# A change to a kernel

A Trainium2 kernel in Tile for eight cores. Each change is traced through the code before it is run; then its result is given, and at the end why.

## The inputs

From the reference program:

~~~python
D_MODEL = 1024
BATCH = 1
SEQ = 512
DEPTH = 1
N_MEM = 256
RMS_EPS = 1e-6
GN_EPS = 1e-5
ATT_HEADS = 8
ATT_HEAD_DIM = 64
ATT_WIDTH = ATT_HEADS * ATT_HEAD_DIM
ROT_DIM = ATT_HEAD_DIM // 4
ROPE_THETA = 500000.0
DILATED_PATTERNS = ((128, 1), (512, 4), (2048, 16))
RET_HEADS = 4
RET_HEAD_DIM = 128
RET_WIDTH = RET_HEADS * RET_HEAD_DIM
RET_CHUNK = 128
RET_ROPE_THETA = 10000.0
MIX_WIDTH = ATT_WIDTH + RET_WIDTH
IN_PROJ_WIDTH = 3 * ATT_WIDTH + 4 * RET_WIDTH
XATT_HEADS = 4
XATT_HEAD_DIM = D_MODEL // XATT_HEADS
FFN_HIDDEN = -(-(8 * D_MODEL) // (3 * 256)) * 256
kernel_name = "hymba_dilated_retention_hybrid_layer"
_drawn_inputs = setup_float32
def setup_float32(seed: int = 0) -> dict:
    key = jax.random.key(0)
    ks = jax.random.split(key, 20)
    def w(k, shape, fan_in):
        return jax.random.normal(k, shape, jnp.float32) * (fan_in ** -0.5)
    def gain(k, n):
        return 1.0 + 0.05 * jax.random.normal(k, (DEPTH, n), jnp.float32)
    return {
        "x": jax.random.normal(ks[0], (BATCH, SEQ, D_MODEL), jnp.float32),
        "mem": jax.random.normal(ks[1], (BATCH, N_MEM, D_MODEL), jnp.float32),
        "pre_mix_g": gain(ks[2], D_MODEL),
        "post_mix_g": gain(ks[3], D_MODEL),
        "w_in": w(ks[4], (DEPTH, D_MODEL, IN_PROJ_WIDTH), D_MODEL),
        "attn_gn_g": gain(ks[5], ATT_WIDTH),
        "ret_gn_g": gain(ks[6], RET_WIDTH),
        "w_out": w(ks[7], (DEPTH, MIX_WIDTH, D_MODEL), MIX_WIDTH),
        "pre_mem_g": gain(ks[8], D_MODEL),
        "post_mem_g": gain(ks[9], D_MODEL),
        "mem_norm_g": gain(ks[10], D_MODEL),
        "w_q_mem": w(ks[11], (DEPTH, D_MODEL, D_MODEL), D_MODEL),
        "w_kv_mem": w(ks[12], (DEPTH, D_MODEL, 2 * D_MODEL), D_MODEL),
        "w_o_mem": w(ks[13], (DEPTH, D_MODEL, D_MODEL), D_MODEL),
        "pre_ffn_g": gain(ks[14], D_MODEL),
        "post_ffn_g": gain(ks[15], D_MODEL),
        "w_gate_up": w(ks[16], (DEPTH, D_MODEL, 2 * FFN_HIDDEN), D_MODEL),
        "w_down": w(ks[17], (DEPTH, FFN_HIDDEN, D_MODEL), FFN_HIDDEN),
    }
def setup_float32(seed=0):
    import zlib
    import numpy as np
    out = dict(_drawn_inputs(seed))
    spreads = {}
    factors = {'ret_gn_g': 2.731}
    for name, (base, spread) in spreads.items():
        noise = np.random.default_rng([zlib.crc32(name.encode()), seed]).standard_normal(out[name].shape)
        drawn = base * np.exp(spread * noise) if base else spread * noise
        out[name] = __import__('jax').numpy.asarray(drawn.astype(out[name].dtype))
    for name, factor in factors.items():
        out[name] = (out[name] * factor).astype(out[name].dtype)
    return out
def setup_inputs():
    return {k: jnp.asarray(v).astype(jnp.bfloat16) for k, v in setup_float32(0).items()}
~~~

## The kernel

This version passes the check below. Parts that the changes do not touch are left out, as marked.

~~~python
import math
import ml_dtypes
import numpy as np
import concourse.bass as bass
from concourse import mybir
F32 = mybir.dt.float32
BF = mybir.dt.bfloat16
AF = mybir.ActivationFunctionType
OP = mybir.AluOpType
AX = mybir.AxisListType
GROUPS = [list(range(8))]
def input_shard_spec():
    return {"w_down": (None, ("core_a", "core_b", "hbm"), None)}
def _tables():
    p = np.arange(128)
    pos = (np.arange(4)[None, :] * 128 + p[:, None]).astype(np.float64)
    ident = np.eye(128)
    causal = (p[None, :] >= p[:, None]).astype(np.float64)
    inv = 10000.0 ** (-(np.arange(0, 128, 2) / 128.0))
    ang = pos[:, :, None] * inv
    cosr = np.cos(ang).reshape(128, 256)
    sinr = np.sin(ang).reshape(128, 256)
# ... lines 23 to 25 left out
    acos = np.repeat(np.concatenate([ca, ca], -1)[:, :, None, :], 2, axis=2).reshape(128, 128)
    asin = np.repeat(np.concatenate([-sa, sa], -1)[:, :, None, :], 2, axis=2).reshape(128, 128)
    bfa = np.concatenate([acos, asin], 1).astype(ml_dtypes.bfloat16)
# ... lines 29 to 38 left out
def kernel(tc, ins, outs):
    nc = tc.nc
    out = outs[0]
    V, S, G, T = nc.vector, nc.scalar, nc.gpsimd, nc.tensor
    ident_np, bfa_np, bfb_np, amask_np, gam_np = _tables()
    ident_d = nc.inline_tensor(ident_np, name="c_ident")
    bfa_d = nc.inline_tensor(bfa_np, name="c_bfa")
# ... lines 46 to 48 left out
    dma = nc.sync.dma_start
# ... lines 50 to 56 left out
    ET = mybir.EngineType
    with tc.sbuf_pool(name="sb", bufs=1) as sb, tc.sbuf_pool(name="wk", bufs=2) as wk, tc.psum_pool(name="ps", bufs=1) as ps:
        def B(i, shape, dt=F32):
            return ps.tile(shape, dt, tag=f"b{i}", name=f"b{i}")
        yA = sb.tile([128, 8, 64], BF, name="yA")
        GA = sb.tile([128, 8, 8, 128], BF, name="GA")
        VOA = sb.tile([128, 8, 1024], BF, name="VOA")
        hA = [sb.tile([128, 2, 8, 64], BF, name=f"hA{i}") for i in range(4)]
        RA = sb.tile([128, 8, 64], F32, name="RA")
        pA = [sb.tile([128, 8, 256], BF, name=f"pA{i}") for i in range(2)]
        oA = [sb.tile([128, 8, 256], BF, name=f"oA{i}") for i in range(2)]
        every = [yA, GA, VOA, *hA, RA, *pA, *oA]
        with tc.collective(replica_groups=GROUPS, shared_outs=[e[:] for e in every], sems=len(every)) as cc, tc.manual_schedule(engines={ET.PE, ET.Pool, ET.Activation, ET.DVE}):
            def send(i, src, **kw):
                inc = cc.remote_dma_broadcast_einops(every[i][:], src, remote_sem=cc.sems[i], **kw)
                cc.wait_inc(cc.sems[i], inc, acquire=[every[i][:]])
            grow = sb.tile([128, 128], BF, name="grow")
            grow2 = sb.tile([128, 128], BF, name="grow2")
            V.memset(grow[:], 0.0)
            V.memset(grow2[:], 0.0)
            nhalf = sb.tile([128, 8], F32, name="nhalf")
            V.memset(nhalf[:], -0.5)
            ones1 = sb.tile([1, 64], BF, name="ones1")
            V.memset(ones1[:], 1.0)
            warm = sb.tile([128, 512], BF, name="warm")
            V.memset(warm[:], 0.0)
            ident = sb.tile([128, 128], BF, name="ident")
            S.dma_start(out=ident[:], in_=ident_d[:, :])
            S.dma_start(out=grow[0:8, :], in_=ins["pre_mix_g"][0, :].rearrange("(k p) -> k p", p=128))
            x_sb = sb.tile([128, 4, 1024], BF, tag="a8", name="x_sb")
            dma(out=x_sb[:, 0, :], in_=ins["x"][0, 0:128, :])
            for t in range(1, 4):
                dma(out=x_sb[:, t, :], in_=ins["x"][0, t * 128:(t + 1) * 128, :])
            win = ins["w_in"][0].rearrange("(k p) (j c) -> p k j c", p=128, c=512)
            watt = sb.tile([128, 8, 192], BF, tag="d3", name="watt")
            for j in range(3):
                dma(out=watt[:, :, j * 64:(j + 1) * 64], in_=win[:, :, j, bass.ds(c64, 64)])
            bfa = sb.tile([128, 256], BF, name="bfa")
            dma(out=bfa[:], in_=bfa_d[:, :])
            acos = bfa[:, 0:128].rearrange("p (t j f) -> p t j f", t=4, j=2)
            asin = bfa[:, 128:256].rearrange("p (t j f) -> p t j f", t=4, j=2)
            wret = sb.tile([128, 8, 448], BF, tag="c7", name="wret")
            def load_wret(kc):
                ks = slice(kc * 4, kc * 4 + 4)
                dma(out=wret[:, ks, 0:128], in_=win[:, ks, 3, bass.ds(c128, 128)])
                dma(out=wret[:, ks, 128:256], in_=win[:, ks, 4, bass.ds(c128, 128)])
                dma(out=wret[:, ks, 256:320], in_=win[:, ks, 5, bass.ds(c64, 64)])
                dma(out=wret[:, ks, 320:384], in_=win[:, ks, 5, bass.ds(oth64, 64)])
                dma(out=wret[:, ks, 384:448], in_=win[:, ks, 6, bass.ds(c64, 64)])
            load_wret(0)
            amask = sb.tile([128, 512], F32, name="amask")
            dma(out=amask[:], in_=amask_d[:, :])
            load_wret(1)
            mem = sb.tile([128, 1024], BF, tag="e2", name="mem")
            dma(out=mem[:], in_=ins["mem"][0, bass.ds((pid % 2) * 128, 128), :])
            bfb = sb.tile([128, 640], BF, name="bfb")
            dma(out=bfb[:], in_=bfb_d[:, :])
            causal = bfb[:, 0:128]
            cosr = bfb[:, 128:384].rearrange("p (t f) -> p t f", t=4)
            sinr = bfb[:, 384:640].rearrange("p (t f) -> p t f", t=4)
            gam = sb.tile([128, 8], F32, name="gam")
# ... lines 118 to 122 left out
            wkv = sb.tile([128, 8, 512], BF, tag="a8", name="wkv")
# ... lines 124 to 128 left out
            wq = sb.tile([128, 8, 256], BF, name="wq")
# ... lines 130 to 133 left out
            wo = sb.tile([128, 2, 1024], BF, name="wo")
# ... lines 135 to 137 left out
            xown = sb.tile([128, 512], BF, name="xown")
            for n in range(2):
                dma(out=xown[n * 64:(n + 1) * 64, :], in_=ins["x"][0, bass.ds(c64, 64), n * 512:(n + 1) * 512])
            prow = sb.tile([1, 3, 1024], BF, name="prow")
            for i, nme in enumerate(["post_mix_g", "post_mem_g", "post_ffn_g"]):
                dma(out=prow[:, i, :], in_=ins[nme][0:1, :])
            wout = sb.tile([128, 8, 1024], BF, name="wout")
# ... lines 145 to 147 left out
            def rsq(ssum, n, eps, name, w=1):
                v = sb.tile([128, w], F32, name=name + "v")
                r = sb.tile([128, w], F32, name=name)
                V.tensor_scalar(v[:], ssum, 1.0 / n, eps, OP.mult, OP.add)
                G.tensor_tensor(r[:], v[:], nhalf[:, 0:w], OP.pow)
                return r, v
            def fill(n, bank):
                wps = B(bank, [128, 512])
                for _ in range(n):
                    T.matmul(wps[:], warm[:, 0:128], warm[:], start=True, stop=True)
            def gk(i, w):
                return gcol[:, i * 8:(i + 1) * 8].unsqueeze(2).to_broadcast([128, 8, w])
            fill(6, 5)
            gcol = sb.tile([128, 40], F32, name="gcol")
            ss1 = sb.tile([128, 4], F32, name="ss1")
            rstd1 = sb.tile([128, 4], F32, name="rstd1")
            xT = sb.tile([128, 8, 512], BF, tag="b8", name="xT")
            attP = [B(i, [128, 2, 256]) for i in range(2)]
            retP = [B(2 + i, [128, 512]) for i in range(3)]
            def att_proj(t):
                for k in range(8):
                    T.matmul(attP[t // 2][:, t % 2, 0:192], xT[:, k, t * 128:(t + 1) * 128], watt[:, k, :], start=(k == 0), stop=(k == 7))
            def ret_proj(t, ks):
                for k in ks:
                    T.matmul(retP[t][:, 0:448], xT[:, k, t * 128:(t + 1) * 128], wret[:, k, :], start=(k == 0), stop=(k == 7))
            c0, c1 = range(4), range(4, 8)
            gps = B(3, [128, 8], BF)
            T.transpose(gps[:], grow[0:8, :], ident[0:8, 0:8])
            V.tensor_copy(gcol[:, 0:8], gps[:])
            for t in range(4):
                junk = wk.tile([128, 1024], BF, tag="junk", name="junk")
                S.activation(junk[:], x_sb[:, t, :], AF.Square, accum_out=ss1[:, t:t + 1])
                if t == 0:
                    for hh in range(2):
                        xp = B(6 + hh, [128, 4, 128], BF)
                        for k in range(4):
                            T.transpose(xp[:, k, :], x_sb[:, 0, (hh * 4 + k) * 128:(hh * 4 + k + 1) * 128], ident[:])
                        V.tensor_tensor(xT[:, hh * 4:hh * 4 + 4, 0:128], xp[:], gcol[:, hh * 4:hh * 4 + 4].unsqueeze(2).to_broadcast([128, 4, 128]), OP.mult)
                else:
                    xp = B((6, 4, 6, 7)[t], [128, 8, 128], BF)
                    for k in range(8):
                        T.transpose(xp[:, k, :], x_sb[:, t, k * 128:(k + 1) * 128], ident[:])
                    V.tensor_tensor(xT[:, :, t * 128:(t + 1) * 128], xp[:], gk(0, 128), OP.mult)
                if t in (1, 2):
                    fill(2, 5)
                sv = wk.tile([128, 1], F32, name="sv")
                G.tensor_scalar(sv[:], ss1[:, t:t + 1], 1.0 / 1024, 1e-6, OP.mult, OP.add)
                G.tensor_tensor(rstd1[:, t:t + 1], sv[:], nhalf[:, 0:1], OP.pow)
            retP.append(B(5, [128, 512]))
            aqkv = sb.tile([128, 4, 192], BF, name="aqkv")
            for tp in range(2):
                for t in (tp * 2, tp * 2 + 1):
                    att_proj(t)
                for t in (tp * 2, tp * 2 + 1):
                    S.activation(aqkv[:, t, :], attP[tp][:, t % 2, 0:192], AF.Copy, scale=rstd1[:, t:t + 1])
            ret_proj(0, c0)
            ret_proj(1, c0)
            qk8 = aqkv[:, :, 0:128].rearrange("p t (j f) -> p t j f", j=2)
            ta = wk.tile([128, 4, 2, 16], F32, name="ta")
            tb = wk.tile([128, 4, 2, 16], F32, name="tb")
            V.tensor_tensor(ta[:], qk8[:, :, :, 0:16], acos, OP.mult)
            V.tensor_tensor(tb[:, :, :, 0:8], qk8[:, :, :, 8:16], asin[:, :, :, 0:8], OP.mult)
            V.tensor_tensor(tb[:, :, :, 8:16], qk8[:, :, :, 0:8], asin[:, :, :, 8:16], OP.mult)
            V.tensor_tensor(qk8[:, :, :, 0:16], ta[:], tb[:], OP.add)
            aTp = B(6, [128, 4, 128], BF)
            for t in range(4):
                T.transpose(aTp[:, t, :], aqkv[:, t, 0:128], ident[:])
            ret_proj(2, c0)
            ret_proj(3, range(2))
            aqT = sb.tile([64, 512], BF, name="aqT")
            akT = sb.tile([64, 512], BF, name="akT")
            V.tensor_copy(aqT[:], aTp[0:64].rearrange("p t f -> p (t f)"))
            S.copy(akT[:], aTp[64:128].rearrange("p t f -> p (t f)"))
            y_sb = sb.tile([128, 4, 128], BF, name="y_sb")
            amx = sb.tile([128, 4], F32, name="amx")
            anb = sb.tile([128, 4], F32, name="anb")
            al = sb.tile([128, 4], F32, name="al")
            aO = B(7, [128, 4, 64])
            ape, apT = {}, {}
            def att_s(t):
                n = (t + 1) * 128
                asp = B(t % 2, [128, 512])
                T.matmul(asp[:, 0:n], aqT[:, t * 128:(t + 1) * 128], akT[:, 0:n], start=True, stop=True)
                sm = wk.tile([128, 512], F32, tag="sm", name="sm")
                V.tensor_tensor_reduce(sm[:, 0:n], asp[:, 0:n], amask[:, 512 - n:512], 1.0, -3e38, OP.add, OP.max, amx[:, t:t + 1])
                V.tensor_scalar(anb[:, t:t + 1], amx[:, t:t + 1], -0.125, None, OP.mult)
                ape[t] = wk.tile([128, 512], BF, name=f"pe{t % 2}")
                S.activation(ape[t][:, 0:n], sm[:, 0:n], AF.Exp, bias=anb[:, t:t + 1], scale=0.125, accum_out=al[:, t:t + 1])
            def att_t(t0):
                n = 2 * t0 + 3
                pTp = B(6 if t0 == 0 else 1, [128, 7, 128], BF)
                pT = wk.tile([128, 7, 128], BF, name="pT")
                i = 0
                for t in (t0, t0 + 1):
                    for J in range(t + 1):
                        T.transpose(pTp[:, i, :], ape[t][:, J * 128:(J + 1) * 128], ident[:])
                        apT[t, J] = pT[:, i, :]
                        i += 1
                apT[t0] = (pT, pTp, n)
            def att_tc(t0):
                pT, pTp, n = apT[t0]
                (S.copy if t0 else V.tensor_copy)(pT[:, 0:n], pTp[:, 0:n])
            def att_o(t):
                for J in range(t + 1):
                    T.matmul(aO[:, t, :], apT[t, J], aqkv[:, J, 128:192], start=(J == 0), stop=(J == t))
            rsb = sb.tile([128, 4, 448], BF, name="rsb")
            rrot = sb.tile([128, 4, 2, 128], BF, name="rrot")
            rc = [wk.tile([128, 2, 2, 2, 64], BF, name="rc") for _ in range(2)]
            rs = [wk.tile([128, 2, 2, 2, 64], BF, name="rs") for _ in range(2)]
            def ret_ev(t):
                S.activation(rsb[:, t, :], retP[t][:, 0:448], AF.Copy, scale=rstd1[:, t:t + 1])
            def ret_rope(tp):
                t0 = tp * 2
                q4 = rsb[:, t0:t0 + 2, 0:256].rearrange("p t (a f) -> p t a f", a=4)
                cb = cosr[:, t0:t0 + 2, :].unsqueeze(2).to_broadcast([128, 2, 4, 64])
                sbc = sinr[:, t0:t0 + 2, :].unsqueeze(2).to_broadcast([128, 2, 4, 64])
                V.tensor_tensor(rc[tp][:].rearrange("p t j h f -> p t (j h) f"), q4, cb, OP.mult)
                V.tensor_tensor(rs[tp][:].rearrange("p t j h f -> p t (j h) f"), q4, sbc, OP.mult)
                rc4 = rc[tp][:].rearrange("p t j h f -> p (t j) h f")
                rs4 = rs[tp][:].rearrange("p t j h f -> p (t j) h f")
                ro = rrot[:, t0:t0 + 2].rearrange("p t j (h f) -> p (t j) h f", h=2)
                V.tensor_tensor(ro[:, :, 0, :], rc4[:, :, 0, :], rs4[:, :, 1, :], OP.subtract)
                V.tensor_tensor(ro[:, :, 1, :], rc4[:, :, 1, :], rs4[:, :, 0, :], OP.add)
            ssm = sb.tile([128, 1], F32, name="ssm")
            memn = sb.tile([128, 1024], BF, tag="f2", name="memn")
# ... lines 273 to 280 left out
            pair = sb.tile([128, 256], F32, name="pair")
# ... lines 282 to 286 left out
            junk = wk.tile([128, 1024], BF, tag="junk", name="junk")
            V.tensor_tensor_reduce(junk[:], mem[:], mem[:], 1.0, 0.0, OP.mult, OP.add, ssm[:])
            vm = sb.tile([128, 1], F32, name="vm")
            rstm = sb.tile([128, 1], F32, name="rstm")
# ... lines 291 to 301 left out
            rT = [B(2 + j, [128, 4, 128], BF) for j in range(2)]
            def ret_t(tp):
                for t in (tp * 2, tp * 2 + 1):
                    for j in range(2):
                        T.transpose(rT[j][:, t, :], rrot[:, t, j, :], ident[:])
            wqT = sb.tile([128, 2, 1024], BF, name="wqT")
            def wq_t(d, bank):
                wp = B(bank, [128, 8, 128], BF)
                for k in range(8):
                    T.transpose(wp[:, k, :], wq[:, k, d * 128:(d + 1) * 128], ident[:])
                return wp
            def wq_c(wp, d, hh):
                S.copy(wqT[:, d, hh * 512:(hh + 1) * 512], wp[:, hh * 4:hh * 4 + 4, :].rearrange("p k f -> p (k f)"))
            att_t(2)
            att_tc(2)
            rth = sb.tile([128, 4, 64], F32, name="rth")
            S.activation(rth[:], rsb[:, :, 384:448], AF.Tanh, scale=0.5)
            rgs = sb.tile([128, 4, 64], F32, name="rgs")
# ... lines 320 to 328 left out
            memT = sb.tile([128, 8, 128], BF, name="memT")
# ... lines 330 to 333 left out
            asq = wk.tile([128, 4, 64], F32, name="asq")
# ... lines 335 to 338 left out
            rqT = sb.tile([128, 512], BF, name="rqT")
            rkT = sb.tile([128, 512], BF, name="rkT")
# ... lines 341 to 343 left out
            ass = sb.tile([128, 4], F32, name="ass")
            V.tensor_reduce(ass[:], asq[:], AX.X, OP.add)
            al2 = sb.tile([128, 4], F32, name="al2")
            V.scalar_tensor_tensor(al2[:], al[:], 1e-6, al[:], OP.mult, OP.mult)
            av = sb.tile([128, 4], F32, name="av")
            V.scalar_tensor_tensor(av[:], ass[:], 1.0 / 64, al2[:], OP.mult, OP.add)
            ars = sb.tile([128, 4], F32, name="ars")
            G.tensor_tensor(ars[:], av[:], nhalf[:, 0:4], OP.pow)
            rST = sb.tile([128, 4, 512], BF, name="rST")
# ... lines 353 to 360 left out
            kvT = sb.tile([128, 4, 128], BF, name="kvT")
            def kv_mm(d):
                for k in range(8):
                    T.matmul(kvp[:, d, :], wkv[:, k, d * 128:(d + 1) * 128], memT[:, k, :], start=(k == 0), stop=(k == 7))
            wp0 = wq_t(0, 0)
            wq_c(wp0, 0, 0)
            wq_c(wp0, 0, 1)
            rO = [B(b, [128, 2, 128]) for b in (4, 5)]
            rst = sb.tile([128, 4, 6], F32, name="rst")
            rmv = sb.tile([128, 4, 2], F32, name="rmv")
            rve = sb.tile([128, 4], F32, name="rve")
            rrs = sb.tile([128, 4], F32, name="rrs")
            rn = sb.tile([128, 4, 64], F32, name="rn")
# ... lines 374 to 388 left out
            for t in range(4):
                S.activation(y_sb[:, t, 0:64], aO[:, t, :], AF.Copy, scale=ars[:, t:t + 1])
            S.copy(kvT[:, 0:2], kvp[:, 0:2])
            wq_c(wp1, 1, 0)
            wq_c(wp1, 1, 1)
            V.tensor_tensor(y_sb[:, :, 64:128], rn[:], rrs[:].unsqueeze(2).to_broadcast([128, 4, 64]), OP.mult)
            yTp = B(3, [128, 4, 128], BF)
            for t in range(4):
                T.transpose(yTp[:, t, :], y_sb[:, t, :], ident[:])
            yT = sb.tile([128, 512], BF, name="yT")
            V.tensor_scalar(yT[:], yTp[:].rearrange("p t f -> p (t f)"), gcol[:, 32:33], None, OP.mult)
            send(0, yT[:].rearrange("p (s f) -> p s f", s=8), rearrange="R p S f -> S p R f")
            Gm = sb.tile([128, 8, 128], BF, tag="e2", name="Gm")
            gp = [B((2, 0)[hh], [128, 4, 128]) for hh in range(2)]
            for hh in range(2):
                for k in range(4):
                    kk = hh * 4 + k
                    for d in range(2):
                        T.matmul(gp[hh][:, k, :], wqT[:, d, kk * 128:(kk + 1) * 128], kvT[:, d, :], start=(d == 0), stop=(d == 1))
            for k in range(4):
                S.activation(Gm[:, k, :], gp[0][:, k, :], AF.Copy, scale=gcol[:, 16 + k:17 + k])
            V.tensor_tensor(Gm[:, 4:8, :], gp[1][:], gcol[:, 20:24].unsqueeze(2).to_broadcast([128, 4, 128]), OP.mult)
            send(1, Gm[:], repeat="R p k m -> S p k R m")
            kv_mm(2)
            kv_mm(3)
            V.tensor_copy(kvT[:, 2:4], kvp[:, 2:4])
            VOm = sb.tile([128, 1024], BF, tag="f2", name="VOm")
            for hh in range(2):
                vp = B((1, 4)[hh], [128, 512])
                for d in range(2):
                    T.matmul(vp[:], kvT[:, 2 + d, :], wo[:, d, hh * 512:(hh + 1) * 512], start=(d == 0), stop=(d == 1))
                (V.tensor_copy if hh else S.copy)(VOm[:, hh * 512:(hh + 1) * 512], vp[:])
            send(2, VOm[:], repeat="R p c -> S p R c")
            def square_sum(src, w=256):
                jk = wk.tile([128, w], BF, name=f"jk{w}")
                s1 = wk.tile([128, 1], F32, name="s1")
                S.activation(jk[:], src, AF.Square, accum_out=s1[:])
                return s1
            def pair_sum(parts, bank, pr=0):
                tot = B(bank, [128, 1])
                for i, s1 in enumerate(parts):
                    T.matmul(tot[:], pair[:, pr * 128:(pr + 1) * 128], s1[:], start=(i == 0), stop=(i == len(parts) - 1))
                return tot
            def row_mm(banks, groups, lhs, rhs):
                ya = [B(b, [128, 256]) for b in banks]
                for g in groups:
                    for ch in range(2):
                        for r in g:
                            for n in range(2):
                                T.matmul(ya[ch][n * 64:(n + 1) * 64, :], lhs(r), rhs(r, n * 512 + ch * 256), start=(r == groups[0][0]), stop=(r == groups[-1][-1]))
                return ya
            def post_add(ya, i, res, nm, mid):
                tmp = wk.tile([128, 512], F32, tag="sm", name="ptmp")
                xn = sb.tile([128, 512], BF, name=nm)
                sq = [square_sum(ya[0][:])]
                V.tensor_tensor(tmp[:, 0:256], ya[0][:], gpost[:, i, 0:256], OP.mult)
                sq.append(square_sum(ya[1][:]))
                fill(2, 5)
                tot = pair_sum(sq, 6)
                mid()
                rs_, _ = rsq(tot[:], 1024, 1e-6, nm + "r")
                V.tensor_tensor(tmp[:, 256:512], ya[1][:], gpost[:, i, 256:512], OP.mult)
                for ch in range(2):
                    V.scalar_tensor_tensor(xn[:, ch * 256:(ch + 1) * 256], tmp[:, ch * 256:(ch + 1) * 256], rs_[:], res[:, ch * 256:(ch + 1) * 256], OP.mult, OP.add)
                return xn
            gpost = sb.tile([128, 2, 512], BF, name="gpost")
            gpostq = sb.tile([128, 256], BF, name="gpostq")
            def gain(i, bank):
                gq = B(bank, [128, 512])
                for n in range(2):
                    T.matmul(gq[n * 64:(n + 1) * 64, :], ones1[:], prow[:, i, n * 512:(n + 1) * 512], start=True, stop=True)
                S.copy(gpost[:, i, :], gq[:])
            gain(0, 3)
            ya = row_mm((6, 7), [list(range(8))], lambda r: yA[:, r, :], lambda r, c: wout[:, r, c:c + 256])
            gq4 = B(0, [128, 256])
            def gains():
                gain(1, 3)
                for q in range(4):
                    T.matmul(gq4[q * 32:(q + 1) * 32, :], ones1[:, 0:32], prow[:, 2, q * 256:(q + 1) * 256], start=True, stop=True, tile_position=(0, q * 32))
                fill(3, 5)
            x1 = post_add(ya, 0, xown, "x1", gains)
            wgu = sb.tile([128, 8, 2, 352], BF, name="wgu")
            V.tensor_copy(wgu[0:1, 0, 0, 0:1], x1[0:1, 0:1])
            V.tensor_copy(wgu[0:1, 4, 0, 0:1], x1[0:1, 0:1])
            wgu_v = ins["w_gate_up"][0].rearrange("(k p) (j c) -> p k j c", p=128, c=2816)
            for kc in range(2):
                ks = slice(kc * 4, kc * 4 + 4)
                for j in range(2):
                    dma(out=wgu[:, ks, j, :], in_=wgu_v[:, ks, j, bass.ds(c352, 352)])
            x1T = sb.tile([128, 4, 2, 64], BF, name="x1T")
            sq = []
            for i in range(2):
# ... lines 481 to 483 left out
                V.tensor_copy(x1T[:, i * 2:i * 2 + 2], x1Tp[:])
                sq.append(square_sum(x1[:, i * 256:(i + 1) * 256]))
            S.copy(gpostq[:], gq4[:])
            fill(2, 5)
            scp = [B((2, 3)[h], [128, 256]) for h in range(2)]
            korder = (0, 4, 1, 5, 2, 6, 3, 7)
            for h in range(2):
                for i, k in enumerate(korder):
                    if h == 0 and i == 6:
                        tot = pair_sum(sq, 6)
                    for hp in range(2):
                        T.matmul(scp[h][hp * 64:(hp + 1) * 64], x1T[:, k % 4, k // 4, :], GA[:, k, hp * 4 + h * 2:hp * 4 + h * 2 + 2, :].rearrange("p r m -> p (r m)"), start=(i == 0), stop=(i == 7))
            r2, _ = rsq(tot[:], 1024, 1e-6, "r2")
            r2s = sb.tile([128, 1], F32, name="r2s")
            V.tensor_scalar(r2s[:], r2[:], 1.0 / 16, None, OP.mult)
            fill(5, 5)
            cmx = sb.tile([128, 2], F32, name="cmx")
            cnb = sb.tile([128, 2], F32, name="cnb")
            cl = sb.tile([128, 2], F32, name="cl")
            crl = sb.tile([128, 2], F32, name="crl")
            cp = sb.tile([128, 2, 256], BF, name="cp")
            cT = sb.tile([128, 4, 2, 64], BF, name="cT")
            for h in range(2):
                V.tensor_reduce(cmx[:, h:h + 1], scp[h][:], AX.X, OP.max)
                V.tensor_scalar(cnb[:, h:h + 1], cmx[:, h:h + 1], r2s[:], -1.0, OP.mult, OP.mult)
                S.activation(cp[:, h, :], scp[h][:], AF.Exp, bias=cnb[:, h:h + 1], scale=r2s[:], accum_out=cl[:, h:h + 1])
            for h in range(2):
                V.reciprocal(crl[:, h:h + 1], cl[:, h:h + 1])
                V.tensor_scalar(cp[:, h, :], cp[:, h, :], crl[:, h:h + 1], None, OP.mult)
                cTp = B((1, 4)[h], [128, 2, 2, 64], BF)
                for b in range(2):
# ... lines 515 to 520 left out
            hT = [sb.tile([128, 2, 64], BF, name=f"hT{i}") for i in range(4)]
            sq = []
            for c in range(4):
                hTp = B((4, 1, 2, 3)[c], [128, 2, 64], BF)
                T.transpose(hTp[:].rearrange("p n f -> p (n f)"), x2[:, c * 128:(c + 1) * 128], ident[:])
                V.tensor_tensor(hT[c][:], hTp[:], gcol[:, 24 + c:32:4].unsqueeze(2).to_broadcast([128, 2, 64]), OP.mult)
                send(3 + c, hT[c][:], repeat="R p n f -> S p n R f")
                if c % 2:
                    sq.append(square_sum(x2[:, (c - 1) * 128:(c + 1) * 128]))
            fill(2, 7)
            tot = pair_sum(sq, 6)
            r3, _ = rsq(tot[:], 1024, 1e-6, "r3")
            fill(4, 7)
            Rp = B(1, [128, 64])
            T.matmul(Rp[:], r3[0:64, :].to_broadcast([64, 128]), pair[0:64, 0:64], start=True, stop=True)
            Rm = sb.tile([128, 64], F32, name="Rm")
            V.tensor_copy(Rm[:], Rp[:])
            send(7, Rm[:], repeat="R p f -> S p R f")
            x2q = [sb.tile([128, 256], BF, name=f"x2q{i}") for i in range(2)]
            for hf in range(2):
                for q in range(4):
                    dma(out=x2q[hf][q * 32:(q + 1) * 32, :], in_=x2[(q // 2) * 64 + hf * 32:(q // 2) * 64 + hf * 32 + 32, (q % 2) * 256:(q % 2) * 256 + 256])
            wd = sb.tile([128, 3, 1024], BF, tag="c7", name="wd")
            V.tensor_copy(wd[0:1, 0, 0:1], hT[3][0:1, 0, 0:1])
            V.tensor_copy(wd[0:1, 2, 0:1], hT[3][0:1, 0, 0:1])
            dma(out=wd[:, 0:2, :], in_=ins["w_down"][0, 0:256, :].rearrange("(k p) c -> p k c", p=128))
            dma(out=wd[0:96, 2, :], in_=ins["w_down"][0, 256:352, :])
            fill(2, 7)
            RAh = RA[:].rearrange("p r (h f) -> p h r f", h=2)
            hid = sb.tile([128, 3, 2, 8, 32], BF, tag="d3", name="hid")
            gu = [[B(ht * 2 + j, [128, 8, 2, 32]) for j in range(2)] for ht in range(3)]
            def up_mm(cs, ht):
                w = 128 if ht < 2 else 96
                for j in range(2):
                    for c in cs:
                        for n in range(2):
                            T.matmul(gu[ht][j][0:w].rearrange("p r h f -> p (r h f)"), wgu[:, n * 4 + c, j, ht * 128:ht * 128 + w], hA[c][:, n].rearrange("p r f -> p (r f)"), start=(c == 0 and n == 0), stop=(c == 3 and n == 1))
            for c in range(2):
                for ht in range(3):
                    up_mm((c,), ht)
            tot = B(7, [128, 2])
            eps4 = sb.tile([128, 2], F32, name="eps4")
            for hf in range(2):
                s1 = square_sum(x2q[hf][:], 256)
                T.matmul(tot[:, hf:hf + 1], pair[:, 128:256], s1[:], start=True, stop=True)
            V.tensor_scalar(eps4[:], tot[:], 4e-6 / 1024, 4e-12, OP.mult, OP.add)
            for ht in range(3):
                up_mm((2, 3), ht)
                w = 128 if ht < 2 else 96
                gv, uv = [gu[ht][j][0:w].rearrange("p r h f -> p h r f") for j in range(2)]
                parts = [(0, 2)] if ht < 2 else [(0, 1), (1, 2)]
                gt = wk.tile([128, 2, 8, 32], F32, tag="junk", name="gt")
                th = wk.tile([128, 2, 8, 32], F32, tag="sm", name="th")
                gw = wk.tile([128, 2, 8, 32], F32, name="gw")
                for a, b in parts:
                    V.tensor_tensor(gt[0:w, a:b], gv[:, a:b], RAh[0:w, a:b], OP.mult)
                    S.activation(th[0:w, a:b], gt[0:w, a:b], AF.Tanh, scale=0.5)
                for a, b in parts:
                    V.tensor_tensor(gw[0:w, a:b], gt[0:w, a:b], uv[:, a:b], OP.mult)
                    V.scalar_tensor_tensor(hid[0:w, ht, a:b], th[0:w, a:b], 1.0, gw[0:w, a:b], OP.add, OP.mult)
            part_ = sb.tile([128, 2, 8, 256], BF, tag="b8", name="part")
            part = [part_[:, i] for i in range(2)]
            dps = [[B(b, [128, 2, 256]) for b in bs] for bs in ((6, 7, 0, 1), (2, 3, 4, 5))]
            def down_mm(hf, sp_, s2, hts):
                for ht in hts:
                    w = 128 if ht < 2 else 96
                    for q in range(4):
                        T.matmul(dps[hf][sp_][q * 32:(q + 1) * 32, s2, :], hid[0:w, ht, hf, sp_ * 2 + s2, :], wd[0:w, ht, q * 256:(q + 1) * 256], start=(ht == 0), stop=(ht == 2), tile_position=(0, q * 32))
            for sp_ in range(3):
                down_mm(0, sp_, 0, (0, 1))
            for hf in range(2):
                for sp_ in range(4):
                    down_mm(hf, sp_, 0, (2,) if hf == 0 and sp_ < 3 else (0, 1, 2))
                    down_mm(hf, sp_, 1, (0, 1, 2))
                    (S.copy if sp_ % 2 == 0 else V.tensor_copy)(part[hf][:, sp_ * 2:sp_ * 2 + 2, :], dps[hf][sp_][:])
                send(8 + hf, part[hf], rearrange="R p S f -> S p R f")
            for hf in range(2):
                y4 = B(6 + hf, [128, 256])
# ... lines 599 to 607 left out
                tmp = wk.tile([128, 256], F32, tag="sm", name="tmp4")
                V.tensor_tensor(tmp[:], y4[:], gpostq[:], OP.mult)
                x3 = sb.tile([128, 256], BF, name=f"x3{hf}")
# ... lines 611 to 615 left out
~~~

## The check

Each version is built for the chip and then run in the instruction-level simulator with its race detector on. The run must end, and the outputs must be finite and agree with the reference within bounds. A version can fail by a data race, a semaphore race, a deadlock, NaN or inf, wrong values, a read of memory that it has not written, or a refusal by the build. The simulator fills memory that was never written with NaN and refuses most reads of bytes that still belong to an earlier tile. Tile gives a tile its slot at its first write; tiles of one tag take their slots in the order in which the code first writes them, while other ready work may be reordered; a deadlock over slots is found when the kernel is built.

## Change 1, to the kernel above

~~~diff
--- before.py
+++ after.py
@@ -85,28 +85,29 @@
             S.dma_start(out=grow[0:8, :], in_=ins["pre_mix_g"][0, :].rearrange("(k p) -> k p", p=128))
             x_sb = sb.tile([128, 4, 1024], BF, tag="a8", name="x_sb")
             dma(out=x_sb[:, 0, :], in_=ins["x"][0, 0:128, :])
-            for t in range(1, 4):
-                dma(out=x_sb[:, t, :], in_=ins["x"][0, t * 128:(t + 1) * 128, :])
+            dma(out=x_sb[:, 1, :], in_=ins["x"][0, 128:256, :])
             win = ins["w_in"][0].rearrange("(k p) (j c) -> p k j c", p=128, c=512)
             watt = sb.tile([128, 8, 192], BF, tag="d3", name="watt")
             for j in range(3):
                 dma(out=watt[:, :, j * 64:(j + 1) * 64], in_=win[:, :, j, bass.ds(c64, 64)])
-            bfa = sb.tile([128, 256], BF, name="bfa")
-            dma(out=bfa[:], in_=bfa_d[:, :])
-            acos = bfa[:, 0:128].rearrange("p (t j f) -> p t j f", t=4, j=2)
-            asin = bfa[:, 128:256].rearrange("p (t j f) -> p t j f", t=4, j=2)
+            for t in range(2, 4):
+                dma(out=x_sb[:, t, :], in_=ins["x"][0, t * 128:(t + 1) * 128, :])
             wret = sb.tile([128, 8, 448], BF, tag="c7", name="wret")
-            def load_wret(kc):
-                ks = slice(kc * 4, kc * 4 + 4)
+            def load_wret(ks):
                 dma(out=wret[:, ks, 0:128], in_=win[:, ks, 3, bass.ds(c128, 128)])
                 dma(out=wret[:, ks, 128:256], in_=win[:, ks, 4, bass.ds(c128, 128)])
                 dma(out=wret[:, ks, 256:320], in_=win[:, ks, 5, bass.ds(c64, 64)])
                 dma(out=wret[:, ks, 320:384], in_=win[:, ks, 5, bass.ds(oth64, 64)])
                 dma(out=wret[:, ks, 384:448], in_=win[:, ks, 6, bass.ds(c64, 64)])
-            load_wret(0)
+            load_wret(slice(0, 2))
+            bfa = sb.tile([128, 256], BF, name="bfa")
+            dma(out=bfa[:], in_=bfa_d[:, :])
+            acos = bfa[:, 0:128].rearrange("p (t j f) -> p t j f", t=4, j=2)
+            asin = bfa[:, 128:256].rearrange("p (t j f) -> p t j f", t=4, j=2)
+            load_wret(slice(2, 4))
             amask = sb.tile([128, 512], F32, name="amask")
             dma(out=amask[:], in_=amask_d[:, :])
-            load_wret(1)
+            load_wret(slice(4, 8))
             mem = sb.tile([128, 1024], BF, tag="e2", name="mem")
             dma(out=mem[:], in_=ins["mem"][0, bass.ds((pid % 2) * 128, 128), :])
             bfb = sb.tile([128, 640], BF, name="bfb")
@@ -170,10 +171,11 @@
             def ret_proj(t, ks):
                 for k in ks:
                     T.matmul(retP[t][:, 0:448], xT[:, k, t * 128:(t + 1) * 128], wret[:, k, :], start=(k == 0), stop=(k == 7))
-            c0, c1 = range(4), range(4, 8)
+            c1 = range(4, 8)
             gps = B(3, [128, 8], BF)
             T.transpose(gps[:], grow[0:8, :], ident[0:8, 0:8])
             V.tensor_copy(gcol[:, 0:8], gps[:])
+            aqkv = sb.tile([128, 4, 192], BF, name="aqkv")
             for t in range(4):
                 junk = wk.tile([128, 1024], BF, tag="junk", name="junk")
                 S.activation(junk[:], x_sb[:, t, :], AF.Square, accum_out=ss1[:, t:t + 1])
@@ -188,20 +190,20 @@
                     for k in range(8):
                         T.transpose(xp[:, k, :], x_sb[:, t, k * 128:(k + 1) * 128], ident[:])
                     V.tensor_tensor(xT[:, :, t * 128:(t + 1) * 128], xp[:], gk(0, 128), OP.mult)
-                if t in (1, 2):
-                    fill(2, 5)
+                if t >= 1:
+                    att_proj(t - 1)
+                if t == 3:
+                    att_proj(3)
                 sv = wk.tile([128, 1], F32, name="sv")
                 G.tensor_scalar(sv[:], ss1[:, t:t + 1], 1.0 / 1024, 1e-6, OP.mult, OP.add)
                 G.tensor_tensor(rstd1[:, t:t + 1], sv[:], nhalf[:, 0:1], OP.pow)
             retP.append(B(5, [128, 512]))
-            aqkv = sb.tile([128, 4, 192], BF, name="aqkv")
             for tp in range(2):
                 for t in (tp * 2, tp * 2 + 1):
-                    att_proj(t)
-                for t in (tp * 2, tp * 2 + 1):
                     S.activation(aqkv[:, t, :], attP[tp][:, t % 2, 0:192], AF.Copy, scale=rstd1[:, t:t + 1])
-            ret_proj(0, c0)
-            ret_proj(1, c0)
+            for t in range(4):
+                ret_proj(t, range(2))
+            ret_proj(0, range(2, 4))
             qk8 = aqkv[:, :, 0:128].rearrange("p t (j f) -> p t j f", j=2)
             ta = wk.tile([128, 4, 2, 16], F32, name="ta")
             tb = wk.tile([128, 4, 2, 16], F32, name="tb")
@@ -212,8 +214,8 @@
             aTp = B(6, [128, 4, 128], BF)
             for t in range(4):
                 T.transpose(aTp[:, t, :], aqkv[:, t, 0:128], ident[:])
-            ret_proj(2, c0)
-            ret_proj(3, range(2))
+            ret_proj(1, range(2, 4))
+            ret_proj(2, range(2, 4))
             aqT = sb.tile([64, 512], BF, name="aqT")
             akT = sb.tile([64, 512], BF, name="akT")
             V.tensor_copy(aqT[:], aTp[0:64].rearrange("p t f -> p (t f)"))
@@ -363,7 +365,7 @@
                 for k in range(8):
                     T.matmul(kvp[:, d, :], wkv[:, k, d * 128:(d + 1) * 128], memT[:, k, :], start=(k == 0), stop=(k == 7))
             wp0 = wq_t(0, 0)
-            wq_c(wp0, 0, 0)
+            V.tensor_copy(wqT[:, 0, 0:512], wp0[:, 0:4, :].rearrange("p k f -> p (k f)"))
             wq_c(wp0, 0, 1)
             rO = [B(b, [128, 2, 128]) for b in (4, 5)]
             rst = sb.tile([128, 4, 6], F32, name="rst")
@@ -392,19 +394,21 @@
             wq_c(wp1, 1, 0)
             wq_c(wp1, 1, 1)
             V.tensor_tensor(y_sb[:, :, 64:128], rn[:], rrs[:].unsqueeze(2).to_broadcast([128, 4, 64]), OP.mult)
-            yTp = B(3, [128, 4, 128], BF)
-            for t in range(4):
-                T.transpose(yTp[:, t, :], y_sb[:, t, :], ident[:])
-            yT = sb.tile([128, 512], BF, name="yT")
-            V.tensor_scalar(yT[:], yTp[:].rearrange("p t f -> p (t f)"), gcol[:, 32:33], None, OP.mult)
-            send(0, yT[:].rearrange("p (s f) -> p s f", s=8), rearrange="R p S f -> S p R f")
             Gm = sb.tile([128, 8, 128], BF, tag="e2", name="Gm")
             gp = [B((2, 0)[hh], [128, 4, 128]) for hh in range(2)]
-            for hh in range(2):
+            def g_mm(hh):
                 for k in range(4):
                     kk = hh * 4 + k
                     for d in range(2):
                         T.matmul(gp[hh][:, k, :], wqT[:, d, kk * 128:(kk + 1) * 128], kvT[:, d, :], start=(d == 0), stop=(d == 1))
+            g_mm(0)
+            yTp = B(3, [128, 4, 128], BF)
+            for t in range(4):
+                T.transpose(yTp[:, t, :], y_sb[:, t, :], ident[:])
+            g_mm(1)
+            yT = sb.tile([128, 512], BF, name="yT")
+            V.tensor_scalar(yT[:], yTp[:].rearrange("p t f -> p (t f)"), gcol[:, 32:33], None, OP.mult)
+            send(0, yT[:].rearrange("p (s f) -> p s f", s=8), rearrange="R p S f -> S p R f")
             for k in range(4):
                 S.activation(Gm[:, k, :], gp[0][:, k, :], AF.Copy, scale=gcol[:, 16 + k:17 + k])
             V.tensor_tensor(Gm[:, 4:8, :], gp[1][:], gcol[:, 20:24].unsqueeze(2).to_broadcast([128, 4, 128]), OP.mult)
@@ -412,22 +416,17 @@
             kv_mm(2)
             kv_mm(3)
             V.tensor_copy(kvT[:, 2:4], kvp[:, 2:4])
-            VOm = sb.tile([128, 1024], BF, tag="f2", name="VOm")
-            for hh in range(2):
-                vp = B((1, 4)[hh], [128, 512])
-                for d in range(2):
-                    T.matmul(vp[:], kvT[:, 2 + d, :], wo[:, d, hh * 512:(hh + 1) * 512], start=(d == 0), stop=(d == 1))
-                (V.tensor_copy if hh else S.copy)(VOm[:, hh * 512:(hh + 1) * 512], vp[:])
-            send(2, VOm[:], repeat="R p c -> S p R c")
             def square_sum(src, w=256):
                 jk = wk.tile([128, w], BF, name=f"jk{w}")
                 s1 = wk.tile([128, 1], F32, name="s1")
                 S.activation(jk[:], src, AF.Square, accum_out=s1[:])
                 return s1
-            def pair_sum(parts, bank, pr=0):
-                tot = B(bank, [128, 1])
+            def pair_sum(parts, bank, pr=0, total=None, tot=None):
+                first = tot is None
+                if first:
+                    tot = B(bank, [128, 1])
                 for i, s1 in enumerate(parts):
-                    T.matmul(tot[:], pair[:, pr * 128:(pr + 1) * 128], s1[:], start=(i == 0), stop=(i == len(parts) - 1))
+                    T.matmul(tot[:], pair[:, pr * 128:(pr + 1) * 128], s1[:], start=(first and i == 0), stop=((total is None or not first) and i == len(parts) - 1))
                 return tot
             def row_mm(banks, groups, lhs, rhs):
                 ya = [B(b, [128, 256]) for b in banks]
@@ -443,8 +442,10 @@
                 sq = [square_sum(ya[0][:])]
                 V.tensor_tensor(tmp[:, 0:256], ya[0][:], gpost[:, i, 0:256], OP.mult)
                 sq.append(square_sum(ya[1][:]))
-                fill(2, 5)
-                tot = pair_sum(sq, 6)
+                fill(1, 5)
+                tot = pair_sum(sq[:1], 2, total=2)
+                fill(1, 5)
+                pair_sum(sq[1:], 2, total=2, tot=tot)
                 mid()
                 rs_, _ = rsq(tot[:], 1024, 1e-6, nm + "r")
                 V.tensor_tensor(tmp[:, 256:512], ya[1][:], gpost[:, i, 256:512], OP.mult)
@@ -462,10 +463,16 @@
             ya = row_mm((6, 7), [list(range(8))], lambda r: yA[:, r, :], lambda r, c: wout[:, r, c:c + 256])
             gq4 = B(0, [128, 256])
             def gains():
+                VOm = sb.tile([128, 1024], BF, tag="f2", name="VOm")
+                for hh in range(2):
+                    vp = B((1, 4)[hh], [128, 512])
+                    for d in range(2):
+                        T.matmul(vp[:], kvT[:, 2 + d, :], wo[:, d, hh * 512:(hh + 1) * 512], start=(d == 0), stop=(d == 1))
+                    (V.tensor_copy if hh else S.copy)(VOm[:, hh * 512:(hh + 1) * 512], vp[:])
+                send(2, VOm[:], repeat="R p c -> S p R c")
                 gain(1, 3)
                 for q in range(4):
                     T.matmul(gq4[q * 32:(q + 1) * 32, :], ones1[:, 0:32], prow[:, 2, q * 256:(q + 1) * 256], start=True, stop=True, tile_position=(0, q * 32))
-                fill(3, 5)
             x1 = post_add(ya, 0, xown, "x1", gains)
             wgu = sb.tile([128, 8, 2, 352], BF, name="wgu")
             V.tensor_copy(wgu[0:1, 0, 0, 0:1], x1[0:1, 0:1])
@@ -489,22 +496,24 @@
             korder = (0, 4, 1, 5, 2, 6, 3, 7)
             for h in range(2):
                 for i, k in enumerate(korder):
-                    if h == 0 and i == 6:
+                    if h == 0 and i == 3:
                         tot = pair_sum(sq, 6)
                     for hp in range(2):
                         T.matmul(scp[h][hp * 64:(hp + 1) * 64], x1T[:, k % 4, k // 4, :], GA[:, k, hp * 4 + h * 2:hp * 4 + h * 2 + 2, :].rearrange("p r m -> p (r m)"), start=(i == 0), stop=(i == 7))
-            r2, _ = rsq(tot[:], 1024, 1e-6, "r2")
-            r2s = sb.tile([128, 1], F32, name="r2s")
-            V.tensor_scalar(r2s[:], r2[:], 1.0 / 16, None, OP.mult)
-            fill(5, 5)
             cmx = sb.tile([128, 2], F32, name="cmx")
             cnb = sb.tile([128, 2], F32, name="cnb")
             cl = sb.tile([128, 2], F32, name="cl")
             crl = sb.tile([128, 2], F32, name="crl")
             cp = sb.tile([128, 2, 256], BF, name="cp")
             cT = sb.tile([128, 4, 2, 64], BF, name="cT")
+            V.tensor_reduce(cmx[:, 0:1], scp[0][:], AX.X, OP.max)
+            r2, _ = rsq(tot[:], 1024, 1e-6, "r2")
+            r2s = sb.tile([128, 1], F32, name="r2s")
+            V.tensor_scalar(r2s[:], r2[:], 1.0 / 16, None, OP.mult)
+            fill(5, 5)
             for h in range(2):
-                V.tensor_reduce(cmx[:, h:h + 1], scp[h][:], AX.X, OP.max)
+                if h:
+                    V.tensor_reduce(cmx[:, h:h + 1], scp[h][:], AX.X, OP.max)
                 V.tensor_scalar(cnb[:, h:h + 1], cmx[:, h:h + 1], r2s[:], -1.0, OP.mult, OP.mult)
                 S.activation(cp[:, h, :], scp[h][:], AF.Exp, bias=cnb[:, h:h + 1], scale=r2s[:], accum_out=cl[:, h:h + 1])
             for h in range(2):
@@ -531,11 +540,6 @@
             tot = pair_sum(sq, 6)
             r3, _ = rsq(tot[:], 1024, 1e-6, "r3")
             fill(4, 7)
-            Rp = B(1, [128, 64])
-            T.matmul(Rp[:], r3[0:64, :].to_broadcast([64, 128]), pair[0:64, 0:64], start=True, stop=True)
-            Rm = sb.tile([128, 64], F32, name="Rm")
-            V.tensor_copy(Rm[:], Rp[:])
-            send(7, Rm[:], repeat="R p f -> S p R f")
             x2q = [sb.tile([128, 256], BF, name=f"x2q{i}") for i in range(2)]
             for hf in range(2):
                 for q in range(4):
@@ -545,7 +549,6 @@
             V.tensor_copy(wd[0:1, 2, 0:1], hT[3][0:1, 0, 0:1])
             dma(out=wd[:, 0:2, :], in_=ins["w_down"][0, 0:256, :].rearrange("(k p) c -> p k c", p=128))
             dma(out=wd[0:96, 2, :], in_=ins["w_down"][0, 256:352, :])
-            fill(2, 7)
             RAh = RA[:].rearrange("p r (h f) -> p h r f", h=2)
             hid = sb.tile([128, 3, 2, 8, 32], BF, tag="d3", name="hid")
             gu = [[B(ht * 2 + j, [128, 8, 2, 32]) for j in range(2)] for ht in range(3)]
@@ -555,15 +558,15 @@
                     for c in cs:
                         for n in range(2):
                             T.matmul(gu[ht][j][0:w].rearrange("p r h f -> p (r h f)"), wgu[:, n * 4 + c, j, ht * 128:ht * 128 + w], hA[c][:, n].rearrange("p r f -> p (r f)"), start=(c == 0 and n == 0), stop=(c == 3 and n == 1))
-            for c in range(2):
-                for ht in range(3):
-                    up_mm((c,), ht)
-            tot = B(7, [128, 2])
-            eps4 = sb.tile([128, 2], F32, name="eps4")
-            for hf in range(2):
-                s1 = square_sum(x2q[hf][:], 256)
-                T.matmul(tot[:, hf:hf + 1], pair[:, 128:256], s1[:], start=True, stop=True)
-            V.tensor_scalar(eps4[:], tot[:], 4e-6 / 1024, 4e-12, OP.mult, OP.add)
+            for ht in range(3):
+                up_mm((0,), ht)
+            Rp = B(7, [128, 64])
+            T.matmul(Rp[:], r3[0:64, :].to_broadcast([64, 128]), pair[0:64, 0:64], start=True, stop=True)
+            Rm = sb.tile([128, 64], F32, name="Rm")
+            V.tensor_copy(Rm[:], Rp[:])
+            send(7, Rm[:], repeat="R p f -> S p R f")
+            for ht in range(3):
+                up_mm((1,), ht)
             for ht in range(3):
                 up_mm((2, 3), ht)
                 w = 128 if ht < 2 else 96
@@ -580,7 +583,7 @@
                     V.scalar_tensor_tensor(hid[0:w, ht, a:b], th[0:w, a:b], 1.0, gw[0:w, a:b], OP.add, OP.mult)
             part_ = sb.tile([128, 2, 8, 256], BF, tag="b8", name="part")
             part = [part_[:, i] for i in range(2)]
-            dps = [[B(b, [128, 2, 256]) for b in bs] for bs in ((6, 7, 0, 1), (2, 3, 4, 5))]
+            dps = [[B(b, [128, 2, 256]) for b in (6, 7, 0, 1)], None]
             def down_mm(hf, sp_, s2, hts):
                 for ht in hts:
                     w = 128 if ht < 2 else 96
@@ -588,6 +591,13 @@
                         T.matmul(dps[hf][sp_][q * 32:(q + 1) * 32, s2, :], hid[0:w, ht, hf, sp_ * 2 + s2, :], wd[0:w, ht, q * 256:(q + 1) * 256], start=(ht == 0), stop=(ht == 2), tile_position=(0, q * 32))
             for sp_ in range(3):
                 down_mm(0, sp_, 0, (0, 1))
+            tot = B(2, [128, 2])
+            eps4 = sb.tile([128, 2], F32, name="eps4")
+            for hf in range(2):
+                s1 = square_sum(x2q[hf][:], 256)
+                T.matmul(tot[:, hf:hf + 1], pair[:, 128:256], s1[:], start=True, stop=True)
+            V.tensor_scalar(eps4[:], tot[:], 4e-6 / 1024, 4e-12, OP.mult, OP.add)
+            dps[1] = [B(b, [128, 2, 256]) for b in (3, 2, 4, 5)]
             for hf in range(2):
                 for sp_ in range(4):
                     down_mm(hf, sp_, 0, (2,) if hf == 0 and sp_ < 3 else (0, 1, 2))
~~~

### Trace

1. The hunks in order.
 - H1: DMA order. x_sb blocks 2 and 3 now follow watt (tag d3), bfa moves behind the first wret piece (tag c7), and wret is loaded in k slices 0:2, 2:4, 4:8.
 - H2: `c0` goes; the aqkv tile() call moves up.
 - H3: att_proj moves into the transpose loop (attP banks 0, 1) and replaces `fill(2, 5)`; ret_proj is reordered (banks 2 to 5).
 - H4: ret_proj(1) and (2) over range(2, 4).
 - H5: one wqT copy goes from ScalarE to VectorE (PSUM bank 0).
 - H6: g_mm(0) before the yTp transposes, g_mm(1) after (banks 2, 0, 3).
 - H7: the VOm block leaves; pair_sum gains total and tot.
 - H8: post_add splits its sum over two calls in bank 2 (was 6).
 - H9: gains() takes the VOm block (banks 1, 4, tag f2, sems[2]) and loses fill(3, 5).
 - H10: pair_sum at i == 3; the first max moves earlier.
 - H11, H12: Rp moves from bank 1 to bank 7 after the first up_mm round (sems[7]); a fill goes.
 - H13, H14: the x2q tot moves from bank 7 to bank 2; dps[1] becomes banks (3, 2, 4, 5).

2. H1: is every byte loaded once? x_sb: block 0, block 1, then `for t in range(2, 4)`. wret: slices of 2, 2 and 4 cover k 0..7, with the same five column pieces 0:128 to 384:448. `win` is still assigned before watt and load_wret. acos and asin are named before the rope lines. Tile's tracked dependencies, not queue order, hold the readers until the data lands, so the reordering only shifts time.

3. H2 and H3: does att_proj read xT that is not written yet? t=1 writes xT columns 128:256, then runs att_proj(0), which reads columns 0:128 written at t=0. t=2 runs att_proj(1). t=3 writes columns 384:512, then runs att_proj(2) and att_proj(3). All four blocks precede their reads.

4. Banks there: attP[0] holds t=0 in columns 0:192 and t=1 in 256:448 of one bank. By the Trainium skill's PSUM page a first matmul clears the bits of the whole bank, not the data. att_proj(0) issues k=0..7 complete before att_proj(1) starts, so no open sum loses its bits. xp uses banks 6 and 7 (t=0), 4, 6, 7; none is 0 or 1.

5. Slots of banks 3, 4 and 5: gps (3) and the t=1 xp (4) are first written before retP[1] and retP[2], whose first writes follow the loop. retP[3] in bank 5 follows fill(6, 5) as before. The tiles are still written after the same predecessors.

6. ret_proj: every t gets k = 0, 1, then t=0 gets 2, 3, then t=1 and t=2 get 2, 3. The old text gave t=0..2 k=0..3 and t=3 k=0, 1. The end state matches, so whatever the left-out lines add to finish t=3 and c1 starts from the same point. Four groups are open together, but in banks 2, 3, 4 and 5, one each, so each `start=(k == 0)` clears only its own bank. No printed line reads `c0` any more; the left-out lines cannot be checked for it.

7. H5: `V.tensor_copy(wqT[:, 0, 0:512], wp0[:, 0:4, :]...)` and the ScalarE `wq_c(wp0, 0, 1)` both read bank 0. Can they collide? Two different engines reading one bank and quadrant is the collision that the PSUM page warns of. Both are reads of one tile, though, and Tile serializes any same-bank pair of two engines within a tensor. The operands are legal: a bf16 read of PSUM, an SBUF output, 512 elements on each side. The pair gets an order.

8. H6: g_mm(0) reads wqT columns 0:512 for d=0 and 1, and kvT[:, 0:2]. Writers: the H5 copy, wq_c(wp1, 1, 0) and `S.copy(kvT[:, 0:2], kvp[:, 0:2])`, all earlier in the text. g_mm(1) reads 512:1024, from wq_c(wp0, 0, 1) and wq_c(wp1, 1, 1). Could PE wait on something behind itself? y_sb needs aO, rn and ars, all produced before; no writer of y_sb reads gp. Bank 2's last printed holder is rT[0] and bank 0's is wp0 (left-out lines may add others), and each printed holder's readers come earlier. No cycle shows.

9. Sends 0 and 1 keep their relative order, each on its own `cc.sems[i]`. send(0) still follows the yT write.

10. H7 and H8, flags by hand. First call: tot None, first True, i=0, start True; `(total is None or not first)` is False, so stop False. Second call: tot given, start False, stop True. The second matmul must add: is a bit of bank 2 cleared in between? Only `fill(1, 5)` runs, in bank 5. So tot = pair·s1a + pair·s1b, the old sum. For `pair_sum(sq, 6)`: first True, total None, start at i=0 and stop at the last, as before.

11. Bank 2 for that tot: its predecessor in the first post_add is gp[0], read by the four Gm activations, earlier on ScalarE. Its successor is scp[0], first written after rsq reads tot. If the left-out lines call post_add again for x2, the predecessor is scp[0], whose reduce and Exp readers come before, and the successor is hTp c=2. A predecessor hidden in lines 481 to 483 or 515 to 520 cannot be excluded by name, but its tile would still be ordered by first write.

12. H9: who writes what VOm needs? kvT[:, 2:4] comes from `V.tensor_copy(kvT[:, 2:4], kvp[:, 2:4])`, before post_add; wo is a load (its lines are partly left out). VOm takes tag f2 after memn, whose readers are earlier. vp is in banks 1 and 4; gain(1, 3) stays in 3, gq4 in 0. The `send(2, ...)` line travels with its wait.

13. Deadlock across cores? row_mm waits for yA from all cores' send(0); every core emits send(0) and send(1) before row_mm, and send(2) needs nothing that another core sends after its own send(2). In gains the VectorE and ScalarE copies of vp wait only on PE, and rs_ comes afterwards. If the sends sit on Pool, the pow of rsq waits behind send(2), whose sources do not depend on rs_. VOA has no printed reader before this block; its expected readers are in the left-out lines after it.

14. H10: at h=0, i=3, pair_sum writes bank 6 while scp[0] is open in bank 2; different banks. sq holds both square_sums, issued before. The moved `V.tensor_reduce(cmx[:, 0:1], scp[0][:]...)` has cmx declared above and scp[0] finished with i=7. For h=1 the reduce remains; for h=0 it is skipped exactly once. cnb still uses r2s, now assigned just before the loop.

15. H11 and H12: send(7) now follows up_mm((0,), ht). That needs hA[0], which send(3) fills on every core before. Rp in bank 7 follows fill(4, 7) and precedes dps[0][1]; Rm's copy is its only reader. r3 is an sb tile of one slot with its own name, still live. RA is read at `gt`, after send(7) and its wait. gu occupies banks 0..5, so neither bank 6 nor 7 overlaps the open sums: c=0, then c=1, then (2, 3), start only at c=0, n=0.

16. H13: `tot = B(2, [128, 2])` succeeds gu[1][0], whose reader is the gt multiply of ht=1. PE first does down_mm(0, 0..2, 0, (0, 1)), in banks 6, 7, 0, which already needs hid of ht=1, so that read is not behind the tot matmul. tot is read by eps4; then dps[1][1], also bank 2, is created and written later. The two columns are separate complete groups, so the second clear is harmless. x2q loads are issued earlier.

17. dps[1] is assigned before `for hf in range(2)` reaches hf=1; down_mm looks it up at call time. Its banks 3, 2, 4, 5 succeed gu[1][1], tot, gu[2][0], gu[2][1], all consumed by the hid lines or eps4. The copies index by sp_, so the swapped bank order changes no data. eps4 exists before its likely reader in left-out lines 599 to 607.

18. Weighing: no printed line gives a fault. The riskiest new access is the split tot in bank 2, closed by `start=(first and i == 0)` with only `fill(1, 5)` in between; next comes tot in bank 2 under gu and dps[1], closed by tile order. What remains open is the left-out lines (names such as c0, banks there). A pass is expected.

Verdict before the run: it passes the check (chance of passing: 87 in 100).

### Result

The version passed the check.

## Why change 1 passed

A near version deadlocked:

~~~text
concourse.bass_interp.DeadlockException: Deadlock detected!
Tile b1_986 (needed by I-987, InstMatmult from kernel.py::564) is waiting for a slot of tag 'b1' (without tag= or offset=, a tile's tag is its name) of pool 'ps' (bufs=1); all of that tag's slots are held by b1_969.
If the tiles on a line above must be live at the same time, raise bufs= for their tag or give some of them another tag.
Core 0, ins I-989, InstTensorCopy from kernel.py::566 deadlocked waiting for instruction I-987, InstMatmult from kernel.py::564 to complete in instruction I-989
[cut]
~~~

From that version to this one:

~~~diff
--- before.py
+++ after.py
@@ -561,5 +561,5 @@
             for ht in range(3):
                 up_mm((0,), ht)
-            Rp = B(1, [128, 64])
+            Rp = B(7, [128, 64])
             T.matmul(Rp[:], r3[0:64, :].to_broadcast([64, 128]), pair[0:64, 0:64], start=True, stop=True)
             Rm = sb.tile([128, 64], F32, name="Rm")
~~~

The place most easily broken is the new position of Rp, between the first and second `up_mm` rounds. `gu` takes banks `ht * 2 + j`, 0 to 5. After `up_mm((0,), ht)` all six are open: their stops come later in PE's order and their readers after those, and `gt` also reads RA, which `send(7, Rm[:], ...)` fills from Rp. The `cc.wait_inc` in `send` holds no engine itself, but a later read of RA waits for the announced count.

`Rp = B(7, [128, 64])` holds. Bank 7's preceding tile is that of `fill(4, 7)`, which has no reader and ends earlier on PE. Rp is then freed by `V.tensor_copy(Rm[:], Rp[:])`, and `dps[0][1]` takes bank 7 afterwards.

The near version differs only in `B(1, ...)`. Its message says that b1_986, needed by a matmul, waits for the one slot of tag `b1` (bufs=1), held by b1_969, and that an InstTensorCopy waits on that matmul. Counted from the hunk header, lines 564 and 566 are the Rp matmul and the Rm copy, so b1_986 is Rp; the tile of tag `b1` first written just before it is `gu[0][1]`. The holder could be freed only by work that follows Rp and needs it.

The old kernel also had `B(1, [128, 64])`, but before any `up_mm`, so Rp was copied out before `gu[0][1]` was first written.

The rule, one slot per tag until its holder is released, comes from the message and the code. Tile found the deadlock, so that version gives no program for a chip.

The trace in hindsight. The forecast was right. Step 15 decided it: "gu occupies banks 0..5, so neither bank 6 nor 7 overlaps the open sums"; it did not spell out the cycle that bank 1 would make. Step 18 ranked the split tot as riskiest, while the near run points to Rp's bank.

Step 1 labels fourteen hunks; the diff has fifteen, and Rp arrives in the thirteenth, not in "H11, H12". The labels of steps 15 and 16 are off with it: the `tot` that step 16 calls H13 arrives in the fifteenth. Step 5 is false in "follows fill(6, 5) as before" and "the same predecessors": before, bank 5's last tile ahead of `retP[3]` came from `fill(2, 5)` at t=2.

Steps 6, 8, 11, 12, 13 and 17 leaned on left-out lines (in step 8, the readers of `rT[0]` are not printed, and its list of what y_sb needs leaves out rrs), and step 13 on a guess about where sends run. The pass settles `c0` and the hidden bank users for the checker.

To carry over. When a PSUM tile moves in between partial rounds of open accumulations, list the banks those sums hold and check that its bank's holder can be released without work that waits on the moved tile.
